# A change to a kernel

A Trainium2 kernel in raw Bass. Each change is traced through the code before it is run; then its result is given, and at the end why.

## The inputs

From the reference program:

~~~python
D_MODEL = 1024
BATCH = 1
SEQ = 128
DEPTH = 4
DEC_BATCH = 1
DEC_SEQ = 256
PAST_LEN = 128
GRID_W = 64
N_MIXERS = 4
Q_BLOCK = 128
RMS_EPS = 1e-6
ROPE_THETA = 10000.0
NEG_INF = -1e30
D_FF = 2816
FFN_RES = 0.5
N_MOD = 9
HEAD_DIM = 64
A_HEADS = 16
A_KV_HEADS = 4
A_WINDOW = 128
B_HEADS = 16
B_KV_HEADS = 4
C_HEADS = 16
C_Q_RANK = 384
C_KV_RANK = 256
C_NOPE = 64
C_ROPE = 32
C_V = 64
C_QK = C_NOPE + C_ROPE
D_HEADS = 16
NA_ROWS = 8
NA_COLS = 16
NA_QCOLS = 16
NA_KCOLS = 2 * NA_COLS
N_A = (DEPTH + 3) // 4
N_B = (DEPTH + 2) // 4
N_C = (DEPTH + 1) // 4
N_D = DEPTH // 4
kernel_name = 'hybrid_diffusion_interleaved_step'
~~~

The reference program's inputs, by name, type and shape:

~~~text
x_prompt: float32 [1, 128, 1024]
x_sample: float32 [1, 256, 1024]
cache_a_k: float32 [1, 1, 128, 4, 64]
cache_a_v: float32 [1, 1, 128, 4, 64]
cache_b_k: float32 [1, 1, 128, 4, 64]
cache_b_v: float32 [1, 1, 128, 4, 64]
cache_c_kv: float32 [1, 1, 128, 256]
cache_c_krope: float32 [1, 1, 128, 32]
cache_d_k: float32 [1, 1, 128, 16, 64]
cache_d_v: float32 [1, 1, 128, 16, 64]
c: float32 [1, 1024]
c_ctx: float32 [1024]
mod_w: float32 [4, 1024, 9216]
mod_b: float32 [4, 9216]
norm_ff1: float32 [4, 1024]
norm_mix: float32 [4, 1024]
norm_ff2: float32 [4, 1024]
ff1_w_gu: float32 [4, 1024, 5632]
ff1_w_down: float32 [4, 2816, 1024]
ff2_w_gu: float32 [4, 1024, 5632]
ff2_w_down: float32 [4, 2816, 1024]
a_w_qkv: float32 [1, 1024, 1536]
a_q_norm: float32 [1, 64]
a_k_norm: float32 [1, 64]
a_sink: float32 [1, 16]
a_w_o: float32 [1, 1024, 1024]
b_w_qkv: float32 [1, 1024, 1536]
b_q_norm: float32 [1, 64]
b_k_norm: float32 [1, 64]
b_w_o: float32 [1, 1024, 1024]
c_w_down: float32 [1, 1024, 672]
c_q_lnorm: float32 [1, 384]
c_kv_lnorm: float32 [1, 256]
c_w_uq: float32 [1, 384, 1536]
c_w_ukv: float32 [1, 256, 2048]
c_q_norm: float32 [1, 96]
c_k_norm: float32 [1, 96]
c_w_o: float32 [1, 1024, 1024]
d_w_qkv: float32 [1, 1024, 3072]
d_q_norm: float32 [1, 64]
d_k_norm: float32 [1, 64]
d_rpb: float32 [1, 16, 15, 31]
d_w_o: float32 [1, 1024, 1024]
~~~

## The kernel

This version passes the check below. Parts that the changes do not touch are left out, as marked.

~~~python
from contextlib import ExitStack
import numpy as np
import concourse.bass as bass
from concourse import mybir
ALU = mybir.AluOpType
ACT = mybir.ActivationFunctionType
AX = mybir.AxisListType
F32 = mybir.dt.float32
F32R = mybir.dt.float32r
P = 128
D = 1024
KD = D // P
N_CTX = 128
N_LAT = 256
N_TOK = N_CTX + N_LAT
TT = N_TOK // P
N_MOVE = N_TOK + 2
N_ROW = 448
N_PAST = 128
# ... lines 20 to 23 left out
HD = 64
# ... lines 25 to 30 left out
KQ, KC = C_Q_RANK // P, C_KV_RANK // P
C_QK = C_NOPE + C_ROPE
# ... lines 33 to 43 left out
DN_STEPS = KD
# ... lines 45 to 47 left out
QKV_W = 384
QKV_CHUNK = KD * QKV_W
C_BANKS = ((0, 1, 2), (3, 4, 5))
CT_BANKS = (0, 1, 2, 3, 4)
C_DOWN_COLS = (C_Q_RANK, C_KV_RANK + C_ROPE)
C_UQ_W, C_UKV_W = 2 * C_QK, 2 * 2 * HD
C_UP_CHUNK = KQ * C_UQ_W + KC * C_UKV_W
SLOT = QKV_CHUNK
# ... lines 56 to 58 left out
BOOT_COLS = BOOT_PARTS * D
BOOT_W = BOOT_COLS // 4
BOOT_FLIGHT = 3
B_BOOT = (4, 5)
B_WARM_BOOT, B_WARM = 6, 3
LATE_SLABS = 3
B_NORM = 7
B_DN = (4, 5)
B_S = (0, 2)
B_PT = (4, 5)
B_O = 6
B_P = 7
PAIRS = HEADS // 2
OWN_PAIRS = {"A": 8, "B": 8, "C": 4, "D": 8}
BATCHES = 2 * PAIRS
GROUPS = {"A": 4, "B": 4, "C": 8, "D": 8}
HPG = {"A": 4, "B": 4, "C": 2, "D": 2}
KVPG = {"A": 1, "B": 1, "C": 2, "D": 2}
def stage_kind(s):
    return "ABCD"[(s // 3) % 4] if s % 3 == 1 else "F"
# ... lines 79 to 88 left out
CB = chunk_base()
# ... lines 90 to 107 left out
def proj_bank(kind, g, t):
    if kind == "C" and g == 2:
        return (B_P, B_O)[t % 2]
    if t == 1 and (g == 2 or kind == "D" and g == 3):
        return B_O
    return (t, (B_PT[1], B_O, B_PT[0], B_P)[t] if kind == "C" else (B_P, B_O, B_WARM)[t % 3], B_P)[min(g, 2)]
# ... lines 114 to 142 left out
class Count:
    def __init__(self, sem, start=0):
        self.sem, self.n, self.at = sem, start, {}
    def mark(self, key, times=1):
        self.at[key] = self.n
        self.n += times
    def after(self, key, i=0):
        return self.at[key] + i + 1
class Chain:
    def __init__(self, eng, s):
        self.eng, self.sem, self.base, self.per, self.i, self.local = eng, s, 0, 0, None, 0
# ... lines 154 to 156 left out
    def link(self, ins):
        ins.then_inc(self.sem, 1)
# ... lines 159 to 166 left out
    if kind in "AB":
# ... lines 168 to 171 left out
def build(nc, a, out):
    with ExitStack() as ctx:
        def sb(name, shape, dt=F32):
            return ctx.enter_context(nc.sbuf_tensor(name, shape, dt))[:]
        def sem(name):
            return ctx.enter_context(nc.semaphore(name))
        ps = ctx.enter_context(nc.psum_tensor("ps", [P, 8, 512], F32))[:]
        x = sb("x", [P, KD, N_TOK])
        h_room = [sb(f"h_{what}", [P, KD * N_ROW + ROOM_LO], F32R) for what in ("hi", "lo")]
        w_raw = [sb(f"w_raw{i}", [P, SLOT]) for i in range(2)]
        w_hi = [sb(f"w_hi{i}", [P, SLOT], F32R) for i in range(2)]
        w_lo = [sb(f"w_lo{i}", [P, SLOT], F32R) for i in range(2)]
# ... lines 184 to 187 left out
        ident = sb("ident", [P, P])
        ones = sb("ones", [P, P])
# ... lines 190 to 195 left out
        sq = [sb(f"sq{i}", [P, N_MOVE]) for i in range(2)]
        rbc = sb("rbc", [P, N_MOVE])
        stats_of = sb("stats_of", [P, 8])
        rstd, msq = stats_of[:, 0:4], stats_of[:, 4:8]
        cond_t = sb("cond_t", [P, KD, 32])
        tmp = [sb(f"tmp{i}", [P, N_MOVE]) for i in range(2)]
# ... lines 202 to 204 left out
        w_landed = [sem("w_landed0"), sem("w_landed1")]
# ... lines 206 to 208 left out
        w_split_hi = Count(sem("w_split_hi"))
        w_split_lo = Count(sem("w_split_lo"), 2)
        w_used = Count(sem("w_used"), 2)
# ... lines 212 to 216 left out
        boot_turned = sem("boot_turned")
        mod_in = sem("mod_in")
        slab_used = sem("slab_used")
# ... lines 220 to 225 stand in the diff
        prod_ready = Count(sem("prod_ready"))
        a_ready = Count(sem("a_ready"))
        u_ready = Count(sem("u_ready"), 2)
        rbc_ready = Count(sem("rbc_ready"))
        shift_hi_ready = Count(sem("shift_hi_ready"))
        stats_made = Count(sem("stats_made"))
        ms_ready = Count(sem("ms_ready"))
        rstd_ready = Count(sem("rstd_ready"))
        rbc_made = Count(sem("rbc_made"))
        xr_ready = Count(sem("xr_ready"))
        h_hi_ready = Count(sem("h_hi_ready"))
        h_ready = Count(sem("h_ready"))
# ... lines 238 to 261 left out
        c_kv_made = sem("c_kv_made")
# ... lines 263 to 281 left out
        for s in range(N_STAGE):
# ... lines 283 to 292 left out
            else:
# ... lines 294 to 316 left out
                for p in range(PAIRS):
# ... lines 318 to 320 left out
                    for i in range(2):
                        for c in (s_made, max_ready, sink_shifted, exp_ready, p_scaled, o_made):
                            if c is not sink_shifted or kind == "A":
                                c.mark((s, p, i))
                        pt_made.mark((s, p, i), 2)
                        pt_ready.mark((s, p, i), 2)
                    ot_hi_ready.mark((s, p))
                    ot_ready.mark((s, p))
                wo_half.mark(s, WO_STEPS)
                for g in range(GROUPS[kind]):
                    n_kv += 32 if kind != "C" or g == 0 else 0
                    kv_sent[s, g] = n_kv
            kv_sent[s] = n_kv
# ... lines 334 to 341 stand in the diff
                elif c is not xr_ready:
                    c.mark(s, KD)
        tiles = {}
        for kind in "FABCD":
            with ExitStack() as own:
# ... lines 347 to 349 left out
                if kind == "F":
# ... lines 351 to 431 left out
        act_hi, act_lo = [z[:, ACT_ROOM:ACT_ROOM + KF * N_TOK] for z in tiles["F"]["act"]]
# ... lines 433 to 444 left out
        slab, junk = tiles["F"]["slab"], tiles["F"]["junk"]
        boot = tiles["F"]["boot"]
# ... lines 447 to 454 left out
        for kind in "ABCD":
# ... lines 456 to 459 left out
        n_down = {"A": 0, "B": 0, "C": 2, "D": 0}
# ... lines 461 to 467 left out
        def width(s, c):
            if c == CB[s + 1] - CB[s]:
                return width(s + 1, 0) if s + 1 < N_STAGE else 0
            if stage_kind(s) == "F":
                return GU_CHUNK if c < GU_STEPS else DN_CHUNK
            return chunk_src(s, c)[1]
        def landed(n):
            return 8 * n + 16
# ... lines 476 to 479 left out
        def _(sp):
            def load_w(n, par, dst_w, src):
                sp.wait_ge(w_split_lo.sem, n + par + 1)
                sp.dma_start(w_raw[par][:, 0:dst_w], src).then_inc(w_landed[par], 16)
# ... lines 484 to 494 left out
            sp.dma_start(ident[:], a["ident"]).then_inc(consts_in, 16)
# ... lines 496 to 504 left out
            for s in range(N_STAGE):
                f = 2 * (s // 3) + (s % 3 == 2)
                if stage_kind(s) == "F":
                    for c in range(GU_STEPS + DN_STEPS):
# ... lines 509 to 514 left out
                        if c == 1 and s % 3 == 2:
                            sp.wait_ge(x_updated.sem, x_updated.after(s - 1, KD - 1))
# ... lines 517 to 532 left out
            for m in range(KD):
                sp.wait_ge(x_updated.sem, x_updated.after(N_STAGE - 1, m))
# ... lines 535 to 537 left out
        def _(pool):
            pool.memset(ones[:], 1.0).then_inc(pool_step, 1)
            pool.memset(neghalf[:], -0.5).then_inc(pool_step, 1)
            pool.wait_ge(pool_step, 2)
            def power(dst, src, ready, key, done):
                pool.wait_ge(ready.sem, ready.after(key))
                n = src.shape[1]
                pool.tensor_tensor(dst, src, neghalf[:, 0:n], ALU.pow).then_inc(done.sem, 1)
            for s in range(N_STAGE):
# ... lines 547 to 551 left out
                pool.wait_ge(w_used.sem, w_used.at[s])
# ... lines 553 to 567 left out
                def rotate(g):
# ... lines 569 to 572 left out
                    for e in range(2):
                        ins = pool.tensor_tensor(v["rope"].rearrange(pair, two=2)[:, :, :, e],
                                                 raw.rearrange(pair, two=2)[:, :, :, 1 - e],
                                                 v["sg"].rearrange(pair, two=2)[:, :, :, e], ALU.mult)
                    ins.then_inc(rope_ready.sem, 1)
# ... lines 578 to 588 left out
                for g in range(GROUPS[kind]):
# ... lines 590 to 597 left out
                    if kind == "C":
# ... lines 599 to 604 left out
                        pool.tensor_tensor(v["qn"][:, :, 2:4, C_NOPE:C_QK],
                                           v["krr"][:].unsqueeze(2).to_broadcast([P, 4, 2, C_ROPE]),
                                           r.to_broadcast([P, 4, 2, C_ROPE]), ALU.mult).then_inc(kr_scaled.sem, 1)
# ... lines 608 to 616 left out
                    if kind != "C":
# ... lines 618 to 621 left out
                        pool.dma_start(out[f"new_{kind.lower()}_v"][:, g * kw:(g + 1) * kw],
                                       v["raw"][g % 4][:, 0, QKV_W - kw:QKV_W]).then_inc(kv_out, 16)
            pool.wait_ge(kv_out, kv_sent[N_STAGE - 1])
        @block.tensor
        def _(pe):
            chain = Chain(pe, pe_step)
            pe.sem_inc(w_used.sem, 2)
            def stay_busy(n, bank):
                for _ in range(n):
                    pe.matmul(ps[:, bank, :].rearrange("p (b c) -> p b c", b=4), ones[:],
                              ident[:].unsqueeze(1).to_broadcast([P, 4, P]), start=True, stop=True)
# ... lines 633 to 636 left out
            def stats(s):
                pe.wait_ge(ssq_ready.sem, ssq_ready.after(s - 1, KD - 1))
                for t in range(TT):
                    mm = pe.matmul(ps[:, B_NORM, t:t + 1], ssq[:, t * P:(t + 1) * P], ones[:, 0:1],
                                   start=True, stop=True)
                mm.then_inc(stats_made.sem, 1)
            def mixer_stats(s):
                pe.wait_ge(ssq_ready.sem, ssq_ready.after(s - 1, KD - 2))
                for t in range(TT):
# ... lines 646 to 655 stand in the diff
                    mm = pe.transpose(ps[:, B_NORM, t * P:(t + 1) * P], rstd[:, t:t + 1].to_broadcast([P, P]), ident[:])
                mm.then_inc(rbc_made.sem, 1)
            def gu_first(s):
                h_hi, h_lo = input_of(s)
                pe.wait_ge(w_split_lo.sem, w_split_lo.after(s, 0))
                w = [q[0][:, 0:GU_CHUNK].rearrange("p (k u c) -> p k u c", k=KD, u=2) for q in (w_hi, w_lo)]
                for k in range(KD):
                    pe.wait_ge(h_ready.sem, h_ready.after(s, k))
# ... lines 664 to 671 left out
                mm.then_inc(w_used.sem, 1)
            def gu_step(s, j, par):
                h_hi, h_lo = input_of(s)
                pe.wait_ge(w_split_hi.sem, w_split_hi.after(s, j))
# ... lines 676 to 682 left out
                pe.wait_ge(w_split_lo.sem, w_split_lo.after(s, j))
# ... lines 684 to 687 left out
                mm.then_inc(w_used.sem, 1)
            def dn_step(s, m, par, first=False):
                c = GU_STEPS + m
                pe.wait_ge(w_split_hi.sem, w_split_hi.after(s, c))
                pe.wait_ge(x_updated.sem, x_updated.at[s] + m - 1)
# ... lines 693 to 700 left out
                pe.wait_ge(w_split_lo.sem, w_split_lo.after(s, c))
# ... lines 702 to 704 left out
                mm.then_inc(w_used.sem, 1)
            def project(s, g, t, ks):
                kind = stage_kind(s)
                if kind == "C":
                    if t < TT:
                        up(s, g, t, "q")
                    done(s, g, t, up(s, g, t, "kv"))
                    return
# ... lines 713 to 718 stand in the diff
                                       rh[x2][par][:, k * QKV_W:(k + 1) * QKV_W],
                                       start=(k == 0 and i == 0), stop=(k == KD - 1 and i == 2))
                if ks[-1] == KD - 1:
                    done(s, g, t, mm)
            def projection(s, g, t, k0=0, k1=KD, late=False):
                kind = stage_kind(s)
# ... lines 725 to 731 stand in the diff
                        n -= 1
                    elif kind != "C" and g == 2 and t:
                        n -= 1
                    pe.wait_ge(raw_ready.sem, n)
                project(s, g, t, range(k0, k1))
            def first_projection(s):
                kind = stage_kind(s)
                c = n_down[kind]
                pe.wait_ge(w_split_hi.sem, w_split_hi.after(s, c))
                pe.wait_ge(w_split_lo.sem, w_split_lo.after(s, c))
                for k in range(KD):
                    for t in range(proj_tiles(kind)):
                        if t < 2:
                            pe.wait_ge(h_ready.sem, h_ready.after(s, 2 * k + t))
# ... lines 746 to 854 left out
            def output(s, m, p):
# ... lines 856 to 858 left out
                if p == 0 and m == 0:
                    pe.wait_ge(w_split_hi.sem, w_split_hi.after(s, n))
                    pe.wait_ge(w_split_lo.sem, w_split_lo.after(s, n))
# ... lines 862 to 864 left out
                if p == 0 and m == 2:
                    pe.wait_ge(w_split_hi.sem, w_split_hi.after(s, n))
                    pe.wait_ge(w_split_lo.sem, w_split_lo.after(s, n))
# ... lines 868 to 871 left out
                for i, (lh, rh) in enumerate(((0, 0), (0, 1), (1, 0))):
                    mm = pe.matmul(ps[:, wo_bank(m), 0:N_TOK], (w_hi, w_lo)[lh][par][:, cols], o[rh],
                                   start=(p == 0 and i == 0), stop=(p == PAIRS - 1 and i == 2))
                return mm
            def compress(s):
                v = tiles["C"]
                h_hi, h_lo = input_of(s)
# ... lines 879 to 886 stand in the diff
                                    pe.wait_ge(h_ready.sem, h_ready.after(s, 2 * k + t))
                                for i, (lh, rh) in enumerate(((h_hi, w_hi), (h_hi, w_lo), (h_lo, w_hi))):
                                    mm = pe.matmul(ps[:, C_BANKS[0][t], 0:w], lh[:, k, t * P:(t + 1) * P],
                                                   rh[0][:, k * w:(k + 1) * w],
# ... lines 891 to 897 stand in the diff
                            for i, (lh, rh) in enumerate(((h_hi, w_hi), (h_hi, w_lo), (h_lo, w_hi))):
                                mm = pe.matmul(ps[:, C_BANKS[1][t], 0:w], lh[:, k, t * P:(t + 1) * P],
                                               rh[1][:, k * w:(k + 1) * w],
                                               start=(k == 0 and i == 0), stop=(k == KD - 1 and i == 2))
                        mm.then_inc(*((c_kv_made, 1) if t < TT - 1 else (w_used.sem, 1)))
# ... lines 903 to 909 left out
            def first_groups(s):
                nd = n_down["C"]
                for g in range(2):
                    pe.wait_ge(w_split_hi.sem, w_split_hi.after(s, nd + g))
                    pe.wait_ge(w_split_lo.sem, w_split_lo.after(s, nd + g))
# ... lines 915 to 928 left out
            def up(s, g, t, what):
                v = tiles["C"]
                par = (n_down["C"] + g) % 2
                lh, at, w, col, n = ((v["cqT_hi"], v["cqT_lo"]), 0, C_UQ_W, 0, KQ) if what == "q" else (
# ... lines 933 to 940 left out
            def done(s, g, t, mm):
                mm.then_inc(*((w_used.sem, 1) if t == proj_tiles(stage_kind(s)) - 1 else (proj_made.sem, 1)))
            def boot_rows_of_modulation():
# ... lines 944 to 959 left out
                rows = ident.rearrange("p (n c) -> p n c", n=4)[:, :, 0:2]
# ... lines 961 to 964 left out
                stay_busy(2, B_WARM_BOOT)
            pe.wait_ge(pool_step, 2)
            boot_rows_of_modulation()
# ... lines 968 to 978 stand in the diff
                    with pe.Fori(1, GU_STEPS // 2) as pair:
                        i = 2 * pair
                        for par in range(2):
# ... lines 982 to 984 left out
                    with pe.Fori(1, DN_STEPS // 2) as pair:
# ... lines 986 to 1038 left out
                for c in range(WO_STEPS):
                    n = n_down[kind] + n_g + c
                    par = n % 2
                    pe.wait_ge(w_split_hi.sem, w_split_hi.after(s, n))
                    pe.wait_ge(w_split_lo.sem, w_split_lo.after(s, n))
                    for b in range(2):
                        m = 2 * c + b
                        if m >= 4:
                            pe.wait_ge(x_updated.sem, x_updated.at[s] + m - 1)
# ... lines 1048 to 1050 left out
                        mm.then_inc(wo_half.sem if b == 0 else w_used.sem, 1)
        @block.scalar
        def _(act):
            chain = Chain(act, act_step)
            def split_hi(n, par, w):
                act.wait_ge(w_landed[par], landed(n))
                act.wait_ge(w_used.sem, n + par + 1)
                act.activation(w_hi[par][:, 0:w], w_raw[par][:, 0:w], ACT.Copy).then_inc(w_split_hi.sem, 1)
            def split_hi_half(n, par, w, half):
                act.wait_ge(w_landed[par], landed(n))
                act.wait_ge(w_used.sem, n + par + 1)
                cols = slice(half * w // 2, (half + 1) * w // 2)
# ... lines 1063 to 1068 stand in the diff
                act.wait_ge(slab_used, used(KD * (3 * s + 1) + m))
                if m == 0:
                    act.activation(h_hi[:, :, N_TOK:N_MOVE], mm[:, 0:KD, :], ACT.Copy).then_inc(shift_hi_ready.sem, 1)
                act.activation(h_hi[:, m, 0:P], x[:, m, 0:P], ACT.Copy, scale=mm[:, KD + m, 0:1])
                act.activation(h_hi[:, m, P:N_TOK], x[:, m, P:N_TOK], ACT.Copy,
                               scale=mm[:, KD + m, 1:2]).then_inc(h_hi_ready.sem, 1)
            def modulated_hi(s, k):
                h_hi, h_lo = input_of(s)
                shift = mod[:, 3 * KD * (s % 3) + k, :]
                for c, (i, j) in enumerate(((0, P), (P, N_TOK))):
# ... lines 1079 to 1084 stand in the diff
                if s % 3:
                    if s + 1 < N_STAGE:
                        next_hi(s + 1, m)
            def gu_step(s, j, par, w_next):
                act.wait_ge(a_ready.sem, a_ready.after(s, j))
                z = sq[par]
                act.activation(z[:, 0:P], z[:, 0:P], ACT.Silu, bias=z[:, N_TOK:N_TOK + 1])
                act.activation(z[:, P:N_TOK], z[:, P:N_TOK], ACT.Silu,
                               bias=z[:, N_TOK + 1:N_TOK + 2]).then_inc(silu_ready.sem, 1)
                split_hi(CB[s] + j + 2 - par, par, w_next)
                act.wait_ge(prod_ready.sem, prod_ready.after(s, j))
# ... lines 1096 to 1102 stand in the diff
                elif m == DN_STEPS - 2 and s + 1 < N_STAGE:
                    split_hi(CB[s] + c - par, par, width(s + 1, 0))
            def raw(s, g, t):
                kind = stage_kind(s)
                v = tiles[kind]
                last = t == proj_tiles(kind) - 1
                if last:
                    act.wait_ge(w_used.sem, w_used.after(s, n_down[kind] + g))
# ... lines 1111 to 1115 left out
                if kind != "C":
                    act.activation(v["raw"][g % 4][:, t, :], bank[:, 0:QKV_W], ACT.Copy).then_inc(raw_ready.sem, 1)
# ... lines 1118 to 1122 left out
                act.activation(v["kraw"][g % 2][:, t], kv[:, :, 0, :], ACT.Copy).then_inc(raw_ready.sem, 1)
            def squares_of(s, g):
# ... lines 1125 to 1127 left out
                if kind != "C":
                    if g >= 1:
                        done = hms_ready if kind == "D" else qn_ready
                        act.wait_ge(done.sem, done.after((s, g - 1)))
                    nn = (HPG[kind] + KVPG[kind]) * HD
                    act.activation(v["nrm"][:], v["raw"][g % 4][:, :, 0:nn], ACT.Square).then_inc(rsq_ready.sem, 1)
# ... lines 1134 to 1139 left out
                act.activation(v["sqk"], v["kraw"][g % 2][:], ACT.Square).then_inc(rsq_ready.sem, 1)
            def qk_copies(s, p):
                kind = stage_kind(s)
                v = tiles[kind]
                for i, (what, n, w) in enumerate(qkt_types(kind, p)):
# ... lines 1145 to 1147 left out
                    if kind in "AB":
                        act.activation(dst, src, ACT.Copy).then_inc(qkt_ready.sem, 1)
                    else:
                        j = 0 if what == "q" else 1
                        act.activation(dst, src, ACT.Copy, scale=v["gT"][0:w, j:j + 1]).then_inc(qkt_ready.sem, 1)
# ... lines 1153 to 1163 left out
            def latent_probabilities(s, b):
# ... lines 1165 to 1169 left out
                for i in range(2):
                    j = n - 2 + i
                    ins = act.activation(pr[:, i, at:at + w], ps[:, B_S[b % 2] + i, at:at + w], ACT.Exp,
                                         bias=st[:, 1, j:j + 1], scale=query_scale(kind, p, i, 1 + x),
                                         accum_out=st[:, 2, j:j + 1])
                if kind == "A":
                    act.wait_ge(sink_shifted.sem, sink_shifted.after((s, p, x)))
                    ins = act.activation(st[:, 3, 0:n], st[:, 3, 0:n], ACT.Exp)
                ins.then_inc(exp_ready.sem, 1)
            def p_copy(s, b):
# ... lines 1180 to 1184 left out
                for i in range(2):
                    act.wait_ge(pt_made.sem, pt_made.after((s, p, x), i))
                    act.activation(tiles[kind]["pt"][2 * (b % 2) + i][:, 0:w], ps[:, B_PT[i], 0:w],
                                   ACT.Copy).then_inc(pt_ready.sem, 1)
            def o_hi(s, p):
                act.wait_ge(o_made.sem, o_made.after((s, p, 1)))
                act.activation(turned_out(stage_kind(s), p)[0], ps[:, B_O, 0:N_TOK],
                               ACT.Copy).then_inc(ot_hi_ready.sem, 1)
            def compress(s):
# ... lines 1194 to 1200 left out
                def turned(n):
                    act.wait_ge(c_t_made, n + 1)
                    dst = v["cqT_hi"][:, n, :] if n < KQ else v["ckT_hi"][:, n - KQ, 0:N_TOK]
                    act.activation(dst, ps[:, CT_BANKS[n], 0:N_TOK], ACT.Copy).then_inc(c_hi_ready, 1)
                act.wait_ge(w_used.sem, w_used.after(s, 0))
# ... lines 1206 to 1209 left out
                act.activation(v["ckT_hi"][:, :, N_TOK:N_TOK + N_PAST], v["cache"][:], ACT.Copy).then_inc(c_hi_ready, 1)
                split_hi(CB[s] + 2, 0, width(s, 2))
                for t in range(TT - 1):
                    act.wait_ge(c_kv_made, t + 1)
# ... lines 1214 to 1216 left out
                act.wait_ge(w_used.sem, w_used.after(s, 1))
# ... lines 1218 to 1220 left out
                for t in range(TT):
                    act.wait_ge(c_q_made, t + 1)
                    raw_queries(0, t)
                    ins = act.activation(v["sq0"][:, t].rearrange("p h d -> p (h d)"),
                                         ps[:, proj_bank("C", 0, t), 0:C_UQ_W], ACT.Square)
                ins.then_inc(c_q_sq_ready, 1)
# ... lines 1227 to 1232 left out
            def squares():
                for m in range(KD):
                    if m >= 2:
                        act.wait_ge(ssq_ready.sem, ssq_ready.after(-1, m - 2))
                    act.activation(sq[m % 2][:, 0:N_TOK], x[:, m, :], ACT.Square).then_inc(sq_ready.sem, 1)
# ... lines 1238 to 1240 left out
            for c in range(2):
                act.activation(cond[:, c, :].rearrange("p (b c) -> p b c", b=2), ps[:, 2 * c:2 * c + 2, :],
                               ACT.Copy).then_inc(cond_ready, 1)
            act.wait_ge(x_in, 16)
            squares()
            split_hi(0, 0, GU_CHUNK)
            act.wait_ge(boot_made, 1)
            act.activation(boot_rows, ps[:, B_BOOT[0], 0:BOOT_W], ACT.Copy).then_inc(boot_rows_ready, 1)
            for m in range(KD):
                next_hi(0, m)
# ... lines 1251 to 1259 stand in the diff
                        act.wait_ge(kv_out, kv_sent[s])
                    act.wait_ge(rbc_made.sem, rbc_made.after(s))
                    act.activation(rbc[:, 0:N_TOK], ps[:, B_NORM, 0:N_TOK], ACT.Copy).then_inc(rbc_ready.sem, 1)
# ... lines 1263 to 1289 left out
                for b in range(BATCHES + 3):
                    done = [[(g, t) for g, t, k0, k1, at_end in fills(kind, b) if k1 == KD and at_end == late]
# ... lines 1292 to 1333 left out
                for c in range(WO_STEPS):
# ... lines 1335 to 1337 left out
                    square(s, 2 * c + 1, 1)
        @block.vector
        def _(dve):
            chain = Chain(dve, dve_step)
            for c in (w_split_lo, u_ready, act_ready, x_updated):
                dve.sem_inc(c.sem, 2)
            dve.sem_inc(ssq_ready.sem, 1)
            def split_lo(n, par, w):
# ... lines 1346 to 1351 stand in the diff
                chain.link(dve.scalar_tensor_tensor(out=b[:, :, 1, :], in0=b[:, :, 1, :], scalar=1.0, in1=gains[:],
                                                    op0=ALU.add, op1=ALU.mult))
                b3 = mod_b.rearrange("p (l q t m) -> p l q t m", q=3, t=3, m=KD)
# ... lines 1355 to 1373 left out
            def boot_modulation():
                dve.wait_ge(boot_turned, 1)
                got = ps[:, B_BOOT[1], 0:32].rearrange("p (q n c) -> p n q c", q=4, n=4)
                for t in range(BOOT_PARTS):
# ... lines 1378 to 1384 left out
                    ins = dve.tensor_tensor(z, src, by_row(mod_b[:, t * KD:(t + 1) * KD]), ALU.add)
                ins.then_inc(slab_used, 2 * BOOT_PARTS * KD)
            def mod_ready(s, t):
                dve.wait_ge(slab_used, used(KD * (3 * s + t + 1) - 1))
            def inverse_rms(s):
                dve.wait_ge(stats_made.sem, stats_made.after(s))
                sums = ps[:, B_NORM, 0:TT] if stage_kind(s) == "F" else ps[:, 0:TT, 0]
                dve.tensor_scalar(msq[:, 0:TT], sums, 1.0 / D, RMS_EPS, ALU.mult,
                                  ALU.add).then_inc(ms_ready.sem, 1)
                chain.link(dve.memset(ssq[:], 0.0))
            def next_lo(s, m):
                h_hi, h_lo = input_of(s)
                mm = mod[:, 3 * KD * (s % 3):3 * KD * (s % 3 + 1), :]
                if m == 0:
                    dve.wait_ge(shift_hi_ready.sem, shift_hi_ready.after(s))
                    dve.tensor_tensor(h_lo[:, :, N_TOK:N_MOVE], mm[:, 0:KD, :], h_hi[:, :, N_TOK:N_MOVE], ALU.subtract)
                dve.wait_ge(slab_used, used(KD * (3 * s + 1) + m))
                dve.wait_ge(h_hi_ready.sem, h_hi_ready.after(s, m))
                for c, (i, j) in enumerate(((0, P), (P, N_TOK))):
                    ins = dve.scalar_tensor_tensor(out=h_lo[:, m, i:j], in0=x[:, m, i:j], scalar=mm[:, KD + m, c:c + 1],
                                                   in1=h_hi[:, m, i:j], op0=ALU.mult, op1=ALU.subtract)
                ins.then_inc(h_ready.sem, 1)
            def norm(s):
# ... lines 1408 to 1435 stand in the diff
                dve.tensor_tensor(ssq[:], ssq[:], sq[par][:, 0:N_TOK], ALU.add).then_inc(ssq_ready.sem, 1)
                if s >= 0 and s % 3 and s + 1 < N_STAGE:
                    next_lo(s + 1, m)
            def residual(s, m, bank, done, val):
                dve.wait_ge(done, val)
                g = mod[:, 3 * KD * (s % 3):3 * KD * (s % 3 + 1), :]
                for c, (i, j) in enumerate(((0, P), (P, N_TOK))):
# ... lines 1443 to 1448 stand in the diff
                dve.tensor_tensor(sq[par][:], ps[:, 2 * par, 0:N_MOVE], rbc[:], ALU.mult).then_inc(a_ready.sem, 1)
                dve.tensor_tensor(tmp[par][:], ps[:, 2 * par + 1, 0:N_MOVE], rbc[:], ALU.mult).then_inc(u_ready.sem, 1)
                use_slabs(s, j, (0,) if len(SLABS[s][j]) == 1 else (0, 1))
                dve.wait_ge(silu_ready.sem, silu_ready.after(s, j))
                dve.wait_ge(u_ready.sem, u_ready.after(s, j))
                for c, (a0, a1) in enumerate(((0, P), (P, N_TOK))):
                    ins = dve.scalar_tensor_tensor(out=tmp[par][:, a0:a1], in0=tmp[par][:, a0:a1],
                                                   scalar=tmp[par][:, N_TOK + c:N_TOK + c + 1],
                                                   in1=sq[par][:, a0:a1], op0=ALU.add, op1=ALU.mult)
                ins.then_inc(prod_ready.sem, 1)
# ... lines 1459 to 1462 left out
                dve.tensor_tensor(act_lo[:, cols], tmp[par][:, 0:N_TOK], act_hi[:, cols],
                                  ALU.subtract).then_inc(act_ready.sem, 1)
                split_lo(CB[s] + j + 2 - par, par, w_next)
            def dn_step(s, m, par):
                if m == 0:
                    mod_ready(s, 2)
# ... lines 1469 to 1474 stand in the diff
                    add_squares(s, m, par)
# ... lines 1476 to 1481 stand in the diff
                kind = stage_kind(s)
                v = tiles[kind]
                dve.wait_ge(mixer_in, n_loads[kind])
                if kind == "C":
                    chain.link(dve.tensor_scalar(v["gT"][:, 0:1], v["gT"][:, 0:1], scale_of["C"], None, ALU.mult))
                    tail = v["g"][:, 0, C_NOPE:C_QK]
                    chain.link(dve.tensor_tensor(v["cg"][:], v["cos"][:], tail.unsqueeze(1).to_broadcast([P, 2, C_ROPE]),
# ... lines 1489 to 1509 left out
            def head_sums(s, g):
# ... lines 1511 to 1513 left out
                if kind == "C":
# ... lines 1515 to 1519 left out
                    first, n, width = 6 if g == 0 else 0, 14, C_QK
                else:
                    first = 0
                    nh = HPG[kind] + KVPG[kind]
                    n, width = TT * nh, HD
# ... lines 1525 to 1527 left out
                dve.tensor_scalar(hms, hms, 1.0 / width, RMS_EPS, ALU.mult, ALU.add).then_inc(hms_ready.sem, 1)
# ... lines 1529 to 1556 left out
            def scale_heads(s, g):
# ... lines 1558 to 1577 left out
                ins = dve.tensor_tensor(qn[:, :, 0:nh * HD].rearrange("p t (h d) -> p t h d", h=nh),
                                        src.rearrange("p t (h d) -> p t h d", h=nh),
                                        r.to_broadcast([P, TT, nh, HD]), ALU.mult)
                if kind in "AB" and g:
                    ins.then_inc(qn_ready.sem, 1)
# ... lines 1583 to 1611 left out
            def maximum(s, b):
# ... lines 1613 to 1629 left out
                parts = ([(0, P)] if x == 0 else []) + [(at, N_LAT + N_PAST)]
# ... lines 1631 to 1649 left out
                dve.tensor_tensor(st[:, 3, 0:n].rearrange("p (a h) -> p a h", h=2), nb2, of_heads(v["sink"]),
                                  ALU.add).then_inc(sink_shifted.sem, 1)
            def inverse(s, b):
# ... lines 1653 to 1662 left out
                parts = ([(0, P)] if x == 0 else []) + [(at, N_LAT + N_PAST)]
                for j, (col, w) in enumerate(parts):
                    part = pr[:, :, col:col + w]
                    ins = dve.tensor_tensor(part, part, r[:, 2 * j:2 * j + 2].unsqueeze(2).to_broadcast([P, 2, w]),
# ... lines 1667 to 1672 left out
            def compress(s):
# ... lines 1674 to 1678 left out
                def normed(c, i, j, key):
                    dve.wait_ge(c_rstd_ready.sem, c_rstd_ready.after(key))
                    for t in range(TT):
                        ins = dve.scalar_tensor_tensor(out=v["cdn"][:, t, i:j], in0=v["cdn"][:, t, i:j],
# ... lines 1683 to 1805 left out
def kernel(**inputs):
# ... lines 1807 to 1829 left out
    def qkv(w, heads, kv_heads, groups):
        w = w.reshape(KD, P, -1)
        nq, nk = heads * HD, kv_heads * HD
        parts = [w[:, :, i:i + n].reshape(KD, P, groups, n // groups)
                 for i, n in ((0, nq), (nq, nk), (nq + nk, nk))]
        return np.concatenate(parts, axis=3).transpose(2, 1, 0, 3).reshape(groups, P, QKV_CHUNK)
# ... lines 1836 to 1846 left out
    for kind in "ab":
# ... lines 1848 to 1890 left out
    arrays, ins = {}, {}
    for name, v in a.items():
        v = np.ascontiguousarray(v)
        arrays[f"in_{name}"] = v
        ins[name] = nc.dram_tensor(f"in_{name}", v.shape, F32, kind="ExternalInput").ap()
# ... lines 1896 to 1906 left out
~~~

## The check

Each version is built for the chip and then run in the instruction-level simulator with its race detector on. The run must end, and the outputs must be finite and agree with the reference within bounds. A version can fail by a data race, a semaphore race, a deadlock, NaN or inf, wrong values, a read of memory that it has not written, or a refusal by the build. The simulator fills memory that was never written with NaN and refuses most reads of bytes that still belong to an earlier tile.

## Change 1, to the kernel above

~~~diff
--- before.py
+++ after.py
@@ -220,6 +220,8 @@
         act_ready = Count(sem("act_ready"), 2)
         x_updated = Count(sem("x_updated"), 2)
         sq_ready = Count(sem("sq_ready"))
+        last_ctx_updated = Count(sem("last_ctx_updated"))
+        last_ctx_sq_ready = Count(sem("last_ctx_sq_ready"))
         ssq_ready = Count(sem("ssq_ready"), 1)
         silu_ready = Count(sem("silu_ready"))
         act_hi_ready = Count(sem("act_hi_ready"))
@@ -334,8 +336,12 @@
             for c in (x_updated, sq_ready):
                 c.mark(s, KD)
             ssq_ready.mark(s, KD if stage_kind(s + 1) == "F" else KD - 1)
-            for c in (ms_ready, rstd_ready, rbc_made, stats_made):
+            for c in (ms_ready, rstd_ready, stats_made):
                 c.mark(s)
+            rbc_made.mark(s, 1 if kind == "F" else 2)
+            if stage_kind(s + 1) != "F":
+                last_ctx_updated.mark(s)
+                last_ctx_sq_ready.mark(s)
             for c in (xr_ready, h_hi_ready, h_ready):
                 if kind != "F":
                     c.mark(s, 2 * KD)
@@ -646,10 +652,18 @@
                     pe.matmul(ps[:, t, 0:1], ssq[:, t * P:(t + 1) * P], ones[:, 0:1], start=True, stop=False)
                 pe.matmul(ps[:, B_WARM, 0:2 * P].rearrange("p (b c) -> p b c", b=2), ones[:],
                           ident[:].unsqueeze(1).to_broadcast([P, 2, P]), start=True, stop=True)
+                pe.wait_ge(last_ctx_sq_ready.sem, last_ctx_sq_ready.after(s - 1))
+                pe.matmul(ps[:, 0, 0:1], sq[1][:, 0:P], ones[:, 0:1], start=False, stop=True)
                 pe.wait_ge(sq_ready.sem, sq_ready.after(s - 1, KD - 1))
-                for t in range(TT):
+                for t in range(1, TT):
                     mm = pe.matmul(ps[:, t, 0:1], sq[1][:, t * P:(t + 1) * P], ones[:, 0:1], start=False, stop=True)
                 mm.then_inc(stats_made.sem, 1)
+            def mixer_broadcast(s):
+                pe.wait_ge(rstd_ready.sem, rstd_ready.after(s))
+                for t in range(TT):
+                    mm = pe.transpose(ps[:, B_NORM, t * P:(t + 1) * P], rstd[:, t:t + 1].to_broadcast([P, P]), ident[:])
+                    if t != 1:
+                        mm.then_inc(rbc_made.sem, 1)
             def broadcast(s):
                 pe.wait_ge(rstd_ready.sem, rstd_ready.after(s))
                 for t in range(TT):
@@ -713,6 +727,18 @@
                 par = (n_down[kind] + g) % 2
                 rh = (w_hi, w_lo)
                 h_hi, h_lo = input_of(s)
+                if (g, t) == (1, 0):
+                    for k in ks:
+                        for x1 in (h_hi, h_lo):
+                            pe.matmul(ps[:, proj_bank(kind, g, t), 0:QKV_W], x1[:, k, t * P:(t + 1) * P],
+                                      w_hi[par][:, k * QKV_W:(k + 1) * QKV_W],
+                                      start=(k == 0 and x1 is h_hi), stop=False)
+                    pe.wait_ge(w_split_lo.sem, w_split_lo.after(s, n_down[kind] + g))
+                    for k in ks:
+                        mm = pe.matmul(ps[:, proj_bank(kind, g, t), 0:QKV_W], h_hi[:, k, t * P:(t + 1) * P],
+                                       w_lo[par][:, k * QKV_W:(k + 1) * QKV_W], start=False, stop=(k == KD - 1))
+                    done(s, g, t, mm)
+                    return
                 for k in ks:
                     for i, (x1, x2) in enumerate(((h_hi, 0), (h_hi, 1), (h_lo, 0))):
                         mm = pe.matmul(ps[:, proj_bank(kind, g, t), 0:QKV_W], x1[:, k, t * P:(t + 1) * P],
@@ -725,7 +751,8 @@
                 c = n_down[kind] + g
                 if t == 0 and k0 == 0:
                     pe.wait_ge(w_split_hi.sem, w_split_hi.after(s, c))
-                    pe.wait_ge(w_split_lo.sem, w_split_lo.after(s, c))
+                    if g != 1:
+                        pe.wait_ge(w_split_lo.sem, w_split_lo.after(s, c))
                 if g >= 2 and k0 == 0:
                     n = raw_ready.at[(s, g)] + t
                     if (kind == "C" and (g == 2 and t or (g, t) == (3, 0))) or (kind == "D" and g < 4 and t):
@@ -879,8 +906,8 @@
                 for c in range(2):
                     w = C_DOWN_COLS[c]
                     pe.wait_ge(w_split_hi.sem, w_split_hi.after(s, c))
-                    pe.wait_ge(w_split_lo.sem, w_split_lo.after(s, c))
                     if c == 0:
+                        pe.wait_ge(w_split_lo.sem, w_split_lo.after(s, c))
                         for k in range(KD):
                             for t in range(TT):
                                 if t < 2:
@@ -891,7 +918,16 @@
                                                    start=(k == 0 and i == 0), stop=(k == KD - 1 and i == 2))
                         mm.then_inc(w_used.sem, 1)
                         continue
-                    for t in range(TT):
+                    for k in range(KD):
+                        for lh in (h_hi, h_lo):
+                            pe.matmul(ps[:, C_BANKS[1][0], 0:w], lh[:, k, 0:P], w_hi[1][:, k * w:(k + 1) * w],
+                                      start=(k == 0 and lh is h_hi), stop=False)
+                    pe.wait_ge(w_split_lo.sem, w_split_lo.after(s, c))
+                    for k in range(KD):
+                        mm = pe.matmul(ps[:, C_BANKS[1][0], 0:w], h_hi[:, k, 0:P], w_lo[1][:, k * w:(k + 1) * w],
+                                       start=False, stop=(k == KD - 1))
+                    mm.then_inc(c_kv_made, 1)
+                    for t in range(1, TT):
                         for k in range(KD):
                             if t == TT - 1 and k == KD // 2:
                                 turn_latent(range(KQ), "q")
@@ -968,11 +1004,10 @@
             for s in range(N_STAGE):
                 kind = stage_kind(s)
                 if kind != "F":
-                    stay_busy(1, B_WARM)
                     mixer_stats(s)
                     stay_busy(1, B_WARM)
-                    broadcast(s)
-                    stay_busy(2, B_WARM)
+                    mixer_broadcast(s)
+                    stay_busy(1, B_WARM)
                 if kind == "F":
                     gu_first(s)
                     gu_step(s, 1, 1)
@@ -1063,6 +1098,12 @@
                 ins = act.activation(w_hi[par][:, cols], w_raw[par][:, cols], ACT.Copy)
                 if half == 1:
                     ins.then_inc(w_split_hi.sem, 1)
+            def split_hi_part(n, par, i, j, w):
+                act.wait_ge(w_landed[par], landed(n))
+                act.wait_ge(w_used.sem, n + par + 1)
+                ins = act.activation(w_hi[par][:, i:j], w_raw[par][:, i:j], ACT.Copy)
+                if j == w:
+                    ins.then_inc(w_split_hi.sem, 1)
             def next_hi(s, m):
                 h_hi, h_lo = input_of(s)
                 mm = mod[:, 3 * KD * (s % 3):3 * KD * (s % 3 + 1), :]
@@ -1079,6 +1120,11 @@
                     act.wait_ge(xr_ready.sem, xr_ready.after(s, 2 * k + c))
                     act.activation(h_hi[:, k, i:j], tmp[k % 2][:, i:j], ACT.Identity,
                                    bias=shift[:, c:c + 1]).then_inc(h_hi_ready.sem, 1)
+            def last_square(s, m, par):
+                act.wait_ge(last_ctx_updated.sem, last_ctx_updated.after(s))
+                act.activation(sq[par][:, 0:P], x[:, m, 0:P], ACT.Square).then_inc(last_ctx_sq_ready.sem, 1)
+                act.wait_ge(x_updated.sem, x_updated.after(s, m))
+                act.activation(sq[par][:, P:N_TOK], x[:, m, P:N_TOK], ACT.Square).then_inc(sq_ready.sem, 1)
             def square(s, m, par):
                 act.wait_ge(x_updated.sem, x_updated.after(s, m))
                 act.activation(sq[par][:, 0:N_TOK], x[:, m, :], ACT.Square).then_inc(sq_ready.sem, 1)
@@ -1096,7 +1142,10 @@
                 act.activation(act_hi[:, bass.ds(j * N_TOK, N_TOK)], tmp[par][:, 0:N_TOK],
                                ACT.Copy).then_inc(act_hi_ready.sem, 1)
             def dn_step(s, m, par):
-                square(s, m, par)
+                if m == DN_STEPS - 1 and stage_kind(s + 1) != "F":
+                    last_square(s, m, par)
+                else:
+                    square(s, m, par)
                 c = GU_STEPS + m + 2
                 if m < DN_STEPS - 2:
                     split_hi(CB[s] + c - par, par, DN_CHUNK)
@@ -1251,9 +1300,12 @@
             for s in range(N_STAGE):
                 kind = stage_kind(s)
                 if kind != "F":
-                    split_hi(CB[s], 1, width(s, 1))
+                    w = width(s, 1)
+                    split_hi_part(CB[s], 1, 0, 3 * w // 4, w)
                     for k in range(KD):
                         modulated_hi(s, k)
+                        if k == KD - 3:
+                            split_hi_part(CB[s], 1, 3 * w // 4, w, w)
                 if kind == "F":
                     split_hi(CB[s], 1, GU_CHUNK)
                     if kv_sent[s]:
@@ -1346,6 +1398,11 @@
                 dve.wait_ge(w_split_hi.sem, n + par + 1)
                 dve.tensor_tensor(w_lo[par][:, 0:w], w_raw[par][:, 0:w], w_hi[par][:, 0:w],
                                   ALU.subtract).then_inc(w_split_lo.sem, 1)
+            def split_lo_part(n, par, i, j, w):
+                dve.wait_ge(w_split_hi.sem, n + par + 1)
+                ins = dve.tensor_tensor(w_lo[par][:, i:j], w_raw[par][:, i:j], w_hi[par][:, i:j], ALU.subtract)
+                if j == w:
+                    ins.then_inc(w_split_lo.sem, 1)
             def bias_and_scale():
                 dve.wait_ge(mod_in, 32)
                 b = mod_b.rearrange("p (q t m) -> p q t m", t=3, m=KD)
@@ -1408,28 +1465,29 @@
                 h_hi, h_lo = input_of(s)
                 inverse_rms(s)
                 mod_ready(s, 1)
-                dve.wait_ge(rbc_made.sem, rbc_made.after(s))
                 m = mod[:, 3 * KD * (s % 3):3 * KD * (s % 3 + 1), :]
                 parts = ((0, P), (P, N_TOK))
-                def by_norm(k):
-                    for c, (i, j) in enumerate(parts):
-                        dve.scalar_tensor_tensor(out=tmp[k % 2][:, i:j], in0=x[:, k, i:j], scalar=m[:, KD + k, c:c + 1],
-                                                 in1=ps[:, B_NORM, i:j], op0=ALU.mult,
-                                                 op1=ALU.mult).then_inc(xr_ready.sem, 1)
-                def low(k):
-                    for c, (i, j) in enumerate(parts):
-                        dve.wait_ge(h_hi_ready.sem, h_hi_ready.after(s, 2 * k + c))
-                        dve.scalar_tensor_tensor(out=h_lo[:, k, i:j], in0=tmp[k % 2][:, i:j], scalar=m[:, k, c:c + 1],
-                                                 in1=h_hi[:, k, i:j], op0=ALU.add,
-                                                 op1=ALU.subtract).then_inc(h_ready.sem, 1)
-                by_norm(0)
-                by_norm(1)
-                for k in range(2, KD):
-                    low(k - 2)
-                    dve.wait_ge(h_ready.sem, h_ready.after(s, 2 * k - 3))
-                    by_norm(k)
-                low(KD - 2)
-                low(KD - 1)
+                def by_norm(k, c):
+                    i, j = parts[c]
+                    dve.scalar_tensor_tensor(out=tmp[k % 2][:, i:j], in0=x[:, k, i:j], scalar=m[:, KD + k, c:c + 1],
+                                             in1=ps[:, B_NORM, i:j], op0=ALU.mult,
+                                             op1=ALU.mult).then_inc(xr_ready.sem, 1)
+                def low(k, c):
+                    i, j = parts[c]
+                    dve.wait_ge(h_hi_ready.sem, h_hi_ready.after(s, 2 * k + c))
+                    dve.scalar_tensor_tensor(out=h_lo[:, k, i:j], in0=tmp[k % 2][:, i:j], scalar=m[:, k, c:c + 1],
+                                             in1=h_hi[:, k, i:j], op0=ALU.add,
+                                             op1=ALU.subtract).then_inc(h_ready.sem, 1)
+                for c in range(2):
+                    dve.wait_ge(rbc_made.sem, rbc_made.after(s, c))
+                    by_norm(0, c)
+                for k in range(KD):
+                    for c in range(2):
+                        low(k, c)
+                        if k + 1 < KD:
+                            if k >= 1:
+                                dve.wait_ge(h_ready.sem, h_ready.after(s, 2 * k - 2 + c))
+                            by_norm(k + 1, c)
             def add_squares(s, m, par):
                 dve.wait_ge(sq_ready.sem, sq_ready.after(s, m))
                 dve.wait_ge(ssq_ready.sem, ssq_ready.at[s] + m)
@@ -1443,6 +1501,8 @@
                     xs, gate = x[:, m, i:j], g[:, 2 * KD + m, c:c + 1]
                     ins = dve.scalar_tensor_tensor(out=xs, in0=ps[:, bank, i:j], scalar=gate, in1=xs,
                                                    op0=ALU.mult, op1=ALU.add)
+                    if c == 0 and m == KD - 1 and stage_kind(s + 1) != "F":
+                        ins.then_inc(last_ctx_updated.sem, 1)
                 ins.then_inc(x_updated.sem, 1)
             def gu_step(s, j, par, w_next):
                 dve.wait_ge(w_used.sem, w_used.after(s, j))
@@ -1469,6 +1529,9 @@
                 if m == DN_STEPS - 1:
                     use_slabs(s, GU_STEPS + m, (0, 1))
                 residual(s, m, B_DN[par], w_used.sem, w_used.after(s, GU_STEPS + m))
+                if m == DN_STEPS - 1 and stage_kind(s + 1) == "A":
+                    w = width(s + 1, 0)
+                    split_lo_part(CB[s + 1], 0, 2 * w // 3, w, w)
                 if m < DN_STEPS - 1:
                     use_slabs(s, GU_STEPS + m, (0, 1))
                 if m < DN_STEPS - 1 or stage_kind(s + 1) == "F":
@@ -1476,6 +1539,9 @@
                 c = GU_STEPS + m + 2
                 if m < DN_STEPS - 2:
                     split_lo(CB[s] + c - par, par, DN_CHUNK)
+                elif m == DN_STEPS - 2 and stage_kind(s + 1) == "A":
+                    w = width(s + 1, 0)
+                    split_lo_part(CB[s + 1], 0, 0, 2 * w // 3, w)
                 elif m == DN_STEPS - 2 and s + 1 < N_STAGE:
                     split_lo(CB[s] + c - par, par, width(s + 1, 0))
             def mixer_constants(s):
~~~

### Trace

1. The hunks in order:
- Counts: `last_ctx_updated` and `last_ctx_sq_ready` are new. `rbc_made` marks 2 per mixer stage.
- `mixer_stats`: bank 0 takes `sq[1][:, 0:P]` on its own wait, banks 1 and 2 later.
- `mixer_broadcast`: transposes into bank `B_NORM`, with `rbc_made` increments at t=0 and t=2.
- `project`/`projection`: (1, 0) runs its w_hi products before the w_split_lo wait.
- PE `compress`: tile 0 of chunk 1 is reordered the same way.
- PE stage loop: fewer `stay_busy` calls, and the new broadcast.
- ACT: `split_hi_part`, `last_square`, `dn_step`, and chunk 1 split at 3w/4.
- DVE: `split_lo_part`; `norm` reordered by half; `residual` increments `last_ctx_updated`; A's chunk 0 low split at 2w/3.

2. New counters. `last_ctx_updated.mark(s)` is made when `stage_kind(s + 1) != "F"`, so for s = 0, 3, 6, 9. `residual` increments on c=0, m=7, under the same condition. `last_square` raises `last_ctx_sq_ready` once for each such s. For s=0, `after` gives 1; for s=3 it gives 2. Each wait value equals the number of increments made by then. The last stage has s+1 = 12, which is F, so nothing is marked or raised there. The counts agree.

3. Can `last_square` overwrite `sq[1]` too early? The earlier user of `sq[1]` is m=5, read by DVE in `add_squares(s, 5, 1)`. The residual of m=7 is issued two steps later; m=6's `add_squares` stands between and waits `ssq_ready` at `ssq_ready.at[s] + m`, which is the raised count of m=5's add. The m=7 signal therefore follows that read. PE reads only `sq[1][:, 0:P]` after the first signal, and columns P:N_TOK after `sq_ready`. ACT writes disjoint columns in between. Closed.

4. Statistics groups. Banks 0, 1, 2 each open with `start=True, stop=False` and close once: bank 0 first, then t=1 and t=2. `stats_made` rides the last matmul, and the Trainium skill's TensorE page says matmuls complete in program order. DVE reads `ps[:, 0:TT, 0]` only afterwards. The warm matmul uses bank 3, so it clears no bits of these groups.

5. `norm` order and `tmp` reuse. DVE runs by_norm(0,0), by_norm(0,1), then for k=0: low(0,0), by_norm(1,0), low(0,1), by_norm(1,1). `xr_ready` is raised in the order (0,0), (0,1), (1,0), (1,1), as ACT's `2 * k + c` expects. For k=1, c=0 the wait is `h_ready.after(s, 0)`, which is low(0,0), before by_norm(2,0) writes `tmp[0][:, 0:P]`. For k=6, c=1 the index is 11, which is low(5,1), before by_norm(7,1) writes `tmp[1]`. Each low half itself waited for ACT's `h_hi_ready` of that half, so ACT's read is over too. At k=7 nothing further is written. No hole here.

6. Weight parts. A: w = 3072, so DVE takes 0:2048 after m=6 and 2048:3072 after residual m=7, raising `w_split_lo` only at the second. n is CB[s+1], the same as the former CB[s]+GU_STEPS+8. Does PE need that increment to reach residual 7? Its `dn_step(7)` needs `w_split_lo` of its own earlier chunk only, so no cycle forms. The hi parts are 0:3w/4 and 3w/4:w, with the increment on the second. ACT reaches it after k=5, whose `xr_ready` comes from DVE without chunk 1. No cycle there either.

7. Projection (1, 0). Sixteen w_hi products run, then the `w_split_lo` wait, then eight w_lo products. `start` is only on k=0 with h_hi, and `stop` is at k=7. Tiles t=1 and t=2 follow the wait in queue order. Whether a call passes a partial range of k for g=1 stands in left-out lines and is not assumed. For C, `first_groups` prints its own lo wait for g=0 and g=1.

8. `compress` chunk 1: tile 0 raises `c_kv_made` to 1, tile 1 raises it to 2, and tile 2 raises `w_used`. ACT waits for t+1 with t=0, 1. Counts match.

9. `mixer_broadcast`, with s=1. PE waits `rstd_ready`, then transposes t=0 into `ps[:, 7, 0:128]` with an increment, t=1 into 128:256 without one, and t=2 into 256:384 with one. `rbc_made` for the stage goes base+1 and then base+2. The marks are F 1 and mixer 2; F's `broadcast` has one increment, so the values agree.

10. What does DVE do at base+1? `dve.wait_ge(rbc_made.sem, rbc_made.after(s, 0))` passes on t=0, and `by_norm(0, 0)` reads `in1=ps[:, B_NORM, 0:P]`. The bytes are final. The bank, however, is 7 on all 128 partitions, and PE is still to write t=1 and t=2 into bank 7 on those same partitions. Does anything order them? PE waits for nothing between t=0 and t=2, and DVE's second wait comes before `by_norm(0, 1)` only, behind the first read. The removed line `dve.wait_ge(rbc_made.sem, rbc_made.after(s))` had covered all three transposes. The Trainium skill's PSUM page says a TensorE write and a VectorE read in one bank and quadrant at once raise a collision, even at disjoint columns, and must be guarded by bank.

11. Could timing separate them? The t=1 and t=2 transposes are queued directly behind t=0, with their operands ready, while the DVE read starts on t=0's completion. Overlap is the expected course, and without an edge nothing excludes it. The other newly split accesses lie apart: stats use banks 0, 1, 2, and the residual of m=7 reads bank 5.

12. Forecast: counts, weight parts and `tmp` reuse hold. The unordered pair in bank 7 is met first, at stage 1, on every path through a mixer. The remaining doubt is whether the detector compares banks or only bytes; the check names bank conflicts. A PSUM bank conflict is expected.

Verdict before the run: it fails with a data race (chance of passing: 17 in 100).

### Result

The version failed with a data race.

~~~text
PsumBankConflict: PSUM bank conflict (core 0): DVE READ(ps) and the earlier PE WRITE(ps) both use PSUM bank 7, partitions 0-31, and nothing orders them: the earlier instruction is PE instruction #1667 and engine DVE is only synchronized with PE instructions through #1665.
Prior Instruction I-2111 :  PE Matmult out=[dt.float32@ps_set+3840:[[4096, 128], [1, 128]]] in=[dt.float32@ident_set:[[128, 128], [1, 128]], dt.float32@stats_of_set+2:[[8, 128], [0, 128]]] start_tensor_calc=True stop_tensor_calc=True is_transpose=True tile_size=(128, 128) tile_position=(0, 0)  update:S[rbc_made]++1
Current Instruction I-13999 : DVE TensorScalarPtr wait:S[rbc_made]>=2 out=[dt.float32@tmp0_set:[[386, 128], [1, 128]]] in=[dt.float32@x_set:[[3072, 128], [1, 128]], dt.float32@mod_set+64:[[144, 128], [1, 1]], dt.float32@ps_set+3584:[[4096, 128], [1, 128]]] op0=AluOpType.mult reverse0=False op1=AluOpType.mult reverse1=False apply_transpose=False is_tensor_scalar_addr=False is_scalar_tensor_tensor=True is_tensor_tensor_scan=False negate_second_output=False  update:S[xr_ready]++1
~~~

## Trying a fix

Step 10 found this fault. PE #1667 is the t=2 transpose: offset 3840 is bank 7, column 256. DVE waits `rbc_made` >= 2, which covers only t=0, #1665, and reads from 3584 in bank 7. The early half needs its own bank; `B_DN[0]` is drained by then.

~~~diff
--- before.py
+++ after.py
@@ -662,5 +662,6 @@
                 pe.wait_ge(rstd_ready.sem, rstd_ready.after(s))
                 for t in range(TT):
-                    mm = pe.transpose(ps[:, B_NORM, t * P:(t + 1) * P], rstd[:, t:t + 1].to_broadcast([P, P]), ident[:])
+                    mm = pe.transpose(ps[:, B_NORM if t else B_DN[0], t * P:(t + 1) * P],
+                                      rstd[:, t:t + 1].to_broadcast([P, P]), ident[:])
                     if t != 1:
                         mm.then_inc(rbc_made.sem, 1)
@@ -1471,5 +1472,5 @@
                     i, j = parts[c]
                     dve.scalar_tensor_tensor(out=tmp[k % 2][:, i:j], in0=x[:, k, i:j], scalar=m[:, KD + k, c:c + 1],
-                                             in1=ps[:, B_NORM, i:j], op0=ALU.mult,
+                                             in1=ps[:, B_NORM if c else B_DN[0], i:j], op0=ALU.mult,
                                              op1=ALU.mult).then_inc(xr_ready.sem, 1)
                 def low(k, c):
~~~

DVE now reads bank 4 after t=0, while t=1 and t=2 write bank 7, whose reads follow the second increment. The m=6 residual left bank 4 before `rstd_ready`. The printed later writer, `compress` tile 1, follows every `h_ready`, hence all `by_norm` calls. Counts and space stay unchanged. The risk is a left-out PE use of bank 4 before the first projection ends, or a partial k range for projection (1, 0). A pass is more likely. Chance of passing: 80 in 100.

The patched version passed the check.

The run shows that with t=0 in bank 4 the check finds no conflict, left-out lines included; the patched version was not run on a chip. It cures the fault, adds no wait and keeps the early `by_norm(0, 0)`. "The printed later writer" is not alone: `proj_bank` also gives bank 4 to C's (1, 2), `CT_BANKS` ends with it, and `B_PT` starts with it. Bank 4 is the price; no other printed place needs mending.

## Why change 1 failed

The deciding rule comes from the Trainium skill's PSUM page: two engines' accesses to one bank and quadrant need an order even when their columns differ. Before the change, `norm` waited once, for the increment on the last transpose, and so all three writes came before the first read.

A chip could be harmed where the two accesses overlap in time: the PSUM page reports `PSUM_COLLISION` and mostly wrong data for colliding readers. This kernel was not run on a chip.

The trace in hindsight. The forecast was right. Step 10 decided it, by asking what orders t=1 and t=2 against a read released by t=0, and it holds. Step 9's base+1 equals the printed 2 at stage 1.

One clause of step 12 is false: the printed check does not name bank conflicts, it lists a data race.

The result settles step 12's doubt: the checker compares banks, since columns 0:128 and 256:384 do not overlap. Step 7 left partial k ranges for g=1 to unseen lines; the patched version passed with that code unchanged, so no second fault was hidden there under this check. Step 11's expected overlap in time is a reasoned estimate, not run on a chip.

To carry over. When one completion signal for several PSUM writes is split so that a reader may start earlier, check that every later write of the group to the bank and quadrant being read, even at other columns, is still ordered against that read, or goes to another bank or quadrant.
